# A change to a kernel

A Trainium2 kernel in Tile for eight cores. Each change is traced through the code before it is run; then its result is given, and at the end why.

## The inputs

From the reference program:

~~~python
D_MODEL = 1024
BATCH = 1
SEQ = 256
DEPTH = 1
GRID_W = 64
CTX_LEN = 256
EPS = 1e-6
GLA_HEADS = 4
GLA_DK = 64
GLA_DV = 128
GLA_RANK = 16
GLA_TAU = 16.0
GLA_CHUNK = 64
GLA_QK_W = GLA_HEADS * GLA_DK
GLA_V_W = GLA_HEADS * GLA_DV
MLA_HEADS = 8
MLA_Q_RANK = 256
MLA_KV_RANK = 128
MLA_NOPE = 64
MLA_ROPE = 32
MLA_V = 64
MLA_QK = MLA_NOPE + MLA_ROPE
MLA_SCALE = MLA_QK ** -0.5
ROPE_BASE = 10000.0
Q_BLOCK = 128
N_EXPERTS = 32
TOP_K = 4
D_FF = 1024
SWIGLU_LIMIT = 7.0
SWIGLU_ALPHA = 1.702
IN_SPLITS = (GLA_QK_W, GLA_QK_W, GLA_V_W, GLA_V_W, GLA_RANK, GLA_RANK,
             MLA_Q_RANK, MLA_KV_RANK, MLA_ROPE, D_MODEL, D_MODEL)
D_IN = sum(IN_SPLITS)
kernel_name = "hybrid_gla_mla_moe_diffusion_block"
~~~

The reference program's inputs, by name, type and shape, before any split over the cores:

~~~text
x: bfloat16 [1, 256, 1024]
c: bfloat16 [1, 1024]
ctx: bfloat16 [1, 256, 1024]
c_ctx: bfloat16 [1024]
w_mod: bfloat16 [1, 1024, 6144]
b_mod: bfloat16 [1, 6144]
g_pre_mix: bfloat16 [1, 1024]
g_post_mix: bfloat16 [1, 1024]
g_pre_ffn: bfloat16 [1, 1024]
g_post_ffn: bfloat16 [1, 1024]
w_in: bfloat16 [1, 1024, 4032]
gla_w_a2_f: bfloat16 [1, 16, 256]
gla_b_a_f: bfloat16 [1, 256]
gla_w_a2_b: bfloat16 [1, 16, 256]
gla_b_a_b: bfloat16 [1, 256]
gla_g_norm: bfloat16 [1, 128]
mla_g_q: bfloat16 [1, 256]
mla_w_uq: bfloat16 [1, 256, 768]
mla_g_kv: bfloat16 [1, 128]
mla_w_uk: bfloat16 [1, 128, 512]
mla_w_uv: bfloat16 [1, 128, 512]
w_br_gla: bfloat16 [1, 512, 1024]
w_br_mla: bfloat16 [1, 512, 1024]
w_out: bfloat16 [1, 1024, 1024]
router_w: bfloat16 [1, 1024, 32]
router_b: bfloat16 [1, 32]
w_gate: bfloat16 [1, 32, 1024, 1024]
b_gate: bfloat16 [1, 32, 1024]
w_up: bfloat16 [1, 32, 1024, 1024]
b_up: bfloat16 [1, 32, 1024]
w_down: bfloat16 [1, 32, 1024, 1024]
b_down: bfloat16 [1, 32, 1024]
~~~

## The kernel

This version passes the check below. Parts that the changes do not touch are left out, as marked.

~~~python
import numpy as np
import ml_dtypes
import concourse.bass as bass
from concourse import mybir
DBG = False
DBGN = []
F32 = mybir.dt.float32
BF = mybir.dt.bfloat16
ACTF = mybir.ActivationFunctionType
OP = mybir.AluOpType
AX = mybir.AxisListType
G = [list(range(8))]
ALL = ("core_a", "core_b", "hbm")
EPS = 1e-6
GR = (9, 4, 4, 1)
WB = 26
WARM = 10
WARM2 = 3
INFL = 3
C = 128
def input_shard_spec():
    return {
        "c": (None, ALL),
        "c_ctx": (ALL,),
        "w_mod": (None, ALL, None),
        "gla_w_a2_f": (None, None, ("core_a", "core_b")),
        "gla_w_a2_b": (None, None, ("core_a", "core_b")),
        "gla_b_a_f": (None, ("core_a", "core_b")),
        "gla_b_a_b": (None, ("core_a", "core_b")),
        "gla_g_norm": (None, "hbm"),
        "mla_w_uq": (None, None, ALL),
        "mla_w_uk": (None, None, ALL),
        "mla_w_uv": (None, None, ALL),
        "w_br_gla": (None, None, ALL),
        "w_br_mla": (None, None, ALL),
        "w_out": (None, ALL, None),
        "w_gate": (None, ALL, None, None),
        "b_gate": (None, ALL, None),
        "w_up": (None, ALL, None, None),
        "b_up": (None, ALL, None),
        "w_down": (None, ALL, None, None),
        "b_down": (None, ALL, None),
    }
CN = ["ident", "Tf", "Tb", "Uf", "Ub", "Vf", "Vb", "ones", "iota", "one", "sel"]
def _consts():
    i = np.arange(128)
    s, t = i[:, None], i[None, :]
    same_chunk = (s // 64) == (t // 64)
    k = 1.0 / 16.0
    m = {}
    m["ident"] = (s == t) * 1.0
    m["Tf"] = ((s <= t) & same_chunk) * k
# ... lines 53 to 62 left out
        for pp in range(16):
# ... lines 64 to 69 left out
def _same():
    i = np.arange(128)
    return ((i[:, None] % 32) == (i[None, :] % 32)).astype(np.float32)
def _bsel():
    m = np.zeros((32, 4, 2, 128), np.float32)
    for j in range(4):
        for hf in range(2):
            for q in range(4):
                m[j * 8 + 2 * q + hf, j, hf, q * 32 : q * 32 + 32] = 1.0
    m = m.reshape(32, 1024)
    return np.concatenate([m, m]).astype(ml_dtypes.bfloat16)
# ... lines 81 to 94 left out
def _pairmask():
    m = np.zeros((8, 8), np.float32)
    for r in range(8):
        m[r, 2 * (r // 2)] = 1.0
        m[r, 2 * (r // 2) + 1] = 1.0
    return m
def kernel(tc, ins, outs):
    nc = tc.nc
    V, S, T, P = nc.vector, nc.scalar, nc.tensor, nc.gpsimd
# ... lines 104 to 109 left out
    def dbg(name, ap):
        if DBG:
            d = nc.dram_tensor("dbg_" + name, list(ap.shape), ap.dtype)
            DBGN.append("dbg_" + name)
            nc.scalar.dma_start(out=d[:] if hasattr(d, "__getitem__") else d, in_=ap)
# ... lines 115 to 117 left out
    ORD = mybir.EngineType
    with st:
        st.enter_context(tc.manual_schedule(engines={ORD.SP}))
        wp = st.enter_context(tc.sbuf_pool(name="wp", bufs=WB))
        pp = st.enter_context(tc.sbuf_pool(name="pers", bufs=1))
        ps = st.enter_context(tc.psum_pool(name="ps", bufs=8))
        def psum(shape, dt=F32):
            return ps.tile(shape, dt, tag="b", name="psb")
        S.preload_act_table_set("natural_log_exp_and_others")
        cst = pp.tile([128, len(CN) * 128], BF, name="cst")
        K = {n: cst[:, i * 128 : (i + 1) * 128] for i, n in enumerate(CN)}
        def after(a, b):
            tc.add_manual_dep(
                a.ins, b.ins.name,
                mybir.DependencyInfo(mybir.DependencyClass.NoSync, mybir.DependencyReason.DATA),
                reason="order on the engine",
            )
        def gate_on(d, trig, why="leaves the DMA queues to the exchange"):
            tc.add_manual_dep(
                d.ins, trig.ins.name,
                mybir.DependencyInfo(mybir.DependencyClass.Sync, mybir.DependencyReason.DATA),
                reason=why,
            )
        wt = {}
        stream = []
        def gu_stream(e):
            for h in range(4):
                stream.append(("w_gate", e, h))
                stream.append(("w_up", e, h))
        def d_stream(e):
            for h in range(4):
                stream.append(("w_down", e, h))
        gu_stream(0)
        for e in range(3):
            gu_stream(e + 1)
            d_stream(e)
        d_stream(3)
        issued = []
        def feed(n, trig=None):
            for i_ in range(n):
                if not stream:
                    return
                k, e, h = stream.pop(0)
                w = wp.tile([128, 8, 256], BF, tag="w", name="w")
                src = ins[k][0, e].rearrange("(k p) f -> p k f", p=128)
                d = nc.sync.dma_start(out=w[:], in_=src[:, :, h * 256 : h * 256 + 256])
                if trig is not None and i_ == 0:
                    gate_on(d, trig)
                if len(issued) >= INFL:
                    gate_on(d, issued[-INFL], "bounded number of weight loads in flight")
                issued.append(d)
                wt[(k, e, h)] = w
        vec = pp.tile([128, 96], F32, name="vec")
        mod2 = pp.tile([128, 32], F32, name="mod2")
        bc = pp.tile([128, 4, 256], F32, name="bc")
        bgu = pp.tile([128, 64], F32, name="bgu")
        bdn = pp.tile([4, 1024], BF, name="bdn")
        same = pp.tile([128, 128], F32, name="same")
        X = pp.tile([128, 2, 1024], BF, name="X")
        x1 = pp.tile([128, 256], F32, name="x1")
        cw = pp.tile([128, 2, 4], F32, name="cw")
        ones1 = pp.tile([1, 128], BF, name="ones1")
        V.memset(ones1[:], 1.0)
        zrow = pp.tile([1, 512], BF, name="zrow")
        epsc = pp.tile([128, 1], F32, name="epsc")
        V.memset(epsc[:], EPS)
        lnsc = pp.tile([128, 1], F32, name="lnsc")
        V.memset(lnsc[:], float(np.log(96.0 ** -0.5)))
        mx = ExitStack()
        mp = mx.enter_context(tc.sbuf_pool(name="mix", bufs=1))
        ax = ExitStack()
        ap_ = ax.enter_context(tc.sbuf_pool(name="early", bufs=1))
        xin = ap_.tile([128, 4, 1024], BF, name="xin")
        hxT = mp.tile([128, 8, 512], BF, name="hxT")
        oK2, oQ, oK, oV, oG, oL, oZ = 0, 64, 128, 192, 256, 320, 448
        W = mp.tile([128, 8, 704], BF, name="W")
        wm = ap_.tile([128, 2048], BF, name="wm")
        wm2 = mp.tile([128, 4096], BF, name="wm2")
        vst = ap_.tile([128, 128], BF, name="vst")
        vst2 = pp.tile([64, 128], BF, name="vst2")
        wbr = pp.tile([128, 8, 128], BF, name="wbr")
        wout = pp.tile([128, 1024], BF, name="wout")
        rw = pp.tile([128, 8, 32], BF, name="rw")
        rb = pp.tile([1, 32], BF, name="rb")
        xown = pp.tile([128, 256], BF, name="xown")
        cc2 = mp.tile([128, 2], BF, name="cc2")
        nc.sync.dma_start(out=cc2[:, 0:1], in_=ins["c"][0].unsqueeze(1))
        nc.sync.dma_start(out=cc2[:, 1:2], in_=ins["c_ctx"][:].unsqueeze(1))
        nc.sync.dma_start(out=wm[:], in_=ins["w_mod"][0][:, 0:2048])
        for b in range(2):
            nc.sync.dma_start(out=xin[:, 2 * b : 2 * b + 2, :], in_=ins["x" if b == 0 else "ctx"][0].rearrange("(b p) d -> p b d", p=128))
        nc.scalar.dma_start(out=cst[:, 0:128], in_=cst_d[:, 0:128])
        V.memset(vst[:], 0.0)
        r0 = 0
        VO = {}
        for nm, n in (("b_mod", 48), ("g_pre_mix", 8), ("mla_g_q", 2), ("mla_g_kv", 1), ("g_post_mix", 8), ("g_pre_ffn", 8), ("g_post_ffn", 8)):
            nc.scalar.dma_start(out=vst[r0 : r0 + n, :], in_=ins[nm][0].rearrange("(a b) -> a b", b=128))
            VO[nm] = r0
            r0 += n
        warm = ap_.tile([128, 512], BF, name="warm")
# ... lines 218 to 221 left out
        ec = mp.tile([128, 2], F32, name="ec")
        S.activation(ec[:], cc2[:], ACTF.Exp, scale=-1.0)
        V.tensor_scalar(ec[:], ec[:], 1.0, None, OP.add)
        V.reciprocal(ec[:], ec[:])
        scl = mp.tile([128, 2], BF, name="scl")
        V.tensor_tensor(scl[:], cc2[:], ec[:], OP.mult)
        pmod = psum([128, 32])
        for j in range(16):
            T.matmul(pmod[:, 2 * j : 2 * j + 2], wm[:, j * 128 : j * 128 + 128], scl[:], start=True, stop=True)
        m1 = mp.tile([128, 32], F32, name="m1")
        V.tensor_copy(m1[:], pmod[:])
        m1a = mp.tile([128, 8, 32], F32, name="m1a")
        def gather(dst, src, pat="R p f -> S p R f", srcs=None, form="repeat", dsts=None):
            dsts = dsts or [dst]
            with tc.collective(replica_groups=G, shared_outs=dsts, sems=1) as cc:
                (r,) = cc.sems
                inc = 0
                for (d_, s_, *p_) in srcs or [(dst, src)]:
                    pt_ = p_[0] if p_ else pat
                    inc += cc.remote_dma_broadcast_einops(d_, s_, remote_sem=r, sizes={"b": 2} if "(b p)" in pt_ else None, **{form: pt_})
                cc.wait_inc(r, inc, acquire=dsts)
            return cc.last_trigger
# ... lines 244 to 247 left out
        def wld(o, n, src):
            d = nc.sync.dma_start(out=W[:, :, o : o + n], in_=win[:, :, src])
            if o == oL:
                gate_on(d, trig1)
# ... lines 252 to 262 left out
        wa2 = mp.tile([128, 128], BF, name="wa2")
# ... lines 264 to 268 left out
        wuq = mp.tile([128, 2, 96], BF, name="wuq")
        nc.gpsimd.dma_start(out=wuq[:], in_=ins["mla_w_uq"][0].rearrange("(k p) c -> p k c", p=128))
        wuk = mp.tile([128, 64], BF, name="wuk")
        nc.gpsimd.dma_start(out=wuk[:], in_=ins["mla_w_uk"][0])
        wuv = mp.tile([128, 64], BF, name="wuv")
        nc.gpsimd.dma_start(out=wuv[:], in_=ins["mla_w_uv"][0])
        rope = mp.tile([128, 2, 256], F32, name="rope")
        nc.sync.dma_start(out=rope[64:96].rearrange("p a b -> p (a b)"), in_=rope_d[:])
        gn = mp.tile([128, 64], BF, name="gn")
        nc.gpsimd.dma_start(out=gn[:], in_=ins["gla_g_norm"][0:1, :].to_broadcast([128, 64]))
        pm = mp.tile([128, 8], F32, name="pm")
# ... lines 280 to 283 left out
        bsel = pp.tile([64, 4, 2, 128], BF, name="bsel")
        late = [
            (wbr[0:64, :, :], ins["w_br_gla"][0].rearrange("(k p) c -> p k c", p=64)),
            (wbr[64:128, :, :], ins["w_br_mla"][0].rearrange("(k p) c -> p k c", p=64)),
            (wout[:], ins["w_out"][0]),
            (bsel[:].rearrange("p a b c -> p (a b c)"), bsel_d[:]),
            (vst2[0:32, :], ins["b_gate"][0].rearrange("e (f p) -> (e f) p", p=128)),
            (vst2[32:64, :], ins["b_up"][0].rearrange("e (f p) -> (e f) p", p=128)),
            (same[:], same_d[:]),
        ]
        for q in range(4):
            for b in range(2):
                late.append((
                    xown[q * 32 + b * 16 : q * 32 + b * 16 + 16, :],
                    ins["x"][0][bass.ds(pid * 16 + b * 128, 16), q * 256 : q * 256 + 256],
                ))
# ... lines 300 to 302 left out
        def late_loads(n):
            for _ in range(min(n, len(late))):
                o_, i_ = late.pop(0)
                nc.sync.dma_start(out=o_, in_=i_)
# ... lines 307 to 310 left out
        modc = mp.tile([128, 32], F32, name="modc")
        V.tensor_reduce(modc[:], m1a[:].rearrange("p r f -> p f r"), AX.X, OP.add)
        bm = vec[:, 0:16].unsqueeze(2).to_broadcast([128, 16, 2])
        V.tensor_tensor(modc[:].rearrange("p (j x) -> p j x", x=2), modc[:].rearrange("p (j x) -> p j x", x=2), bm, OP.add)
        avec = mp.tile([128, 8, 2], F32, name="avec")
        gpm = vec[:, VO["g_pre_mix"] : VO["g_pre_mix"] + 8]
        V.scalar_tensor_tensor(avec[:], modc[:, 16:32].rearrange("p (j x) -> p j x", x=2), 1.0, gpm.unsqueeze(2).to_broadcast([128, 8, 2]), OP.add, OP.mult)
        dbg("modc", modc[:])
        ss = mp.tile([128, 4], F32, name="ss")
        junk = ap_.tile([128, 1024], BF, name="junk")
        junk2 = ap_.tile([128, 1024], BF, name="junk2")
        for b in range(4):
            if b % 2 == 0:
                S.activation(junk[:], xin[:, b, :], ACTF.Square, accum_out=ss[:, b : b + 1])
            else:
                V.scalar_tensor_tensor(junk2[:], xin[:, b, :], 1.0, xin[:, b, :], OP.mult, OP.mult, accum_out=ss[:, b : b + 1])
        rstd = mp.tile([128, 4], F32, name="rstd")
        def rsq(out, in_, n):
            S.activation(out, in_, ACTF.Ln, scale=1.0 / n, bias=epsc[0 : out.shape[0], :])
            S.activation(out, out, ACTF.Exp, scale=-0.5)
        dg = ap_.tile([128, 4, 128], BF, name="dg")
        for i in range(2):
            rsq(rstd[:, 2 * i : 2 * i + 2], ss[:, 2 * i : 2 * i + 2], 1024.0)
            for b in (2 * i, 2 * i + 1):
                V.tensor_scalar(dg[:, b, :], K["ident"], rstd[:, b : b + 1], None, OP.mult)
        for kt in range(8):
            pt = psum([128, 512])
            for b in range(4):
                T.matmul(pt[:, b * 128 : b * 128 + 128], xin[:, b, kt * 128 : kt * 128 + 128], dg[:, b, :], start=True, stop=True)
            V.tensor_scalar(hxT[:, kt, 0:256], pt[:, 0:256], avec[:, kt, 0:1], modc[:, 2 * kt : 2 * kt + 1], OP.mult, OP.add)
            S.activation(hxT[:, kt, 256:512], pt[:, 256:512], ACTF.Identity, scale=avec[:, kt, 1:2], bias=modc[:, 2 * kt + 1 : 2 * kt + 2])
        dbg("hxT", hxT[:])
# ... lines 343 to 351 left out
        gp_ = gx.enter_context(tc.sbuf_pool(name="mid", bufs=1, reuse_waits="tile"))
        order.enter_context(tc.manual_schedule(engines={ORD.SP, ORD.PE, ORD.DVE, ORD.Activation}))
        zaT = gp_.tile([128, 512], BF, name="zaT")
        P.memset(zaT[96:128, :], 1.0)
        S.activation(zaT[64:96, :], plat[64:96, :], ACTF.Copy)
        lsrc = mp.tile([48, 512], BF, name="lsrc")
        V.tensor_copy(lsrc[:], plat[0:48, :])
        krT = gp_.tile([128, 512], BF, name="krT")
        S.activation(krT[64:96, :], plat[96:128, :], ACTF.Copy)
        latT = gp_.tile([128, 2, 256], BF, name="latT")
        ckvT = gp_.tile([128, 512], BF, name="ckvT")
# ... lines 363 to 373 left out
        for b in range(4):
            T.matmul(pl[:, b * 128 : b * 128 + 128], zaT[64:128, b * 128 : b * 128 + 128], wa2[64:128, :], start=True, stop=True)
        la = gp_.tile([128, 4, 128], BF, name="la")
        lt = gp_.tile([128, 512], F32, name="lt")
# ... lines 378 to 380 left out
        zt = gp_.tile([128, 4, 128], BF, name="zt")
        gate = gp_.tile([128, 2, 64], F32, name="gate")
        zgs = gp_.tile([128, 2, 64], F32, name="zgs")
# ... lines 384 to 387 left out
        qT = gp_.tile([128, 256], BF, name="qT")
        kT = gp_.tile([128, 256], BF, name="kT")
# ... lines 390 to 396 left out
        for j in range(32):
            T.matmul(pmod2[:, j : j + 1], wm2[:, j * 128 : j * 128 + 128], scl[:, 0:1], start=True, stop=True)
        m2 = gp_.tile([128, 32], F32, name="m2")
        V.tensor_copy(m2[:], pmod2[:])
        m2a = pp.tile([128, 8, 32], F32, name="m2a")
# ... lines 402 to 411 left out
        for b in range(2):
            for d, tn in ((0, "Tf"), (1, "Tb")):
                T.matmul(pc[d * 64 : d * 64 + 64, b * 128 : b * 128 + 128], la[:, b, d * 64 : d * 64 + 64], K[tn], start=True, stop=True)
        pr = psum([128, 512])
        def rmm(ob, d, srcs):
            for i, (mn, sb) in enumerate(srcs):
                T.matmul(pr[:, ob * 128 + d * 64 : ob * 128 + d * 64 + 64], K[mn], la[:, sb, d * 64 : d * 64 + 64], start=i == 0, stop=i == len(srcs) - 1)
# ... lines 419 to 425 left out
        er = gp_.tile([128, 4, 2, 64], F32, name="er")
        S.activation(er[:].rearrange("p a b c -> p (a b c)"), pr[:], ACTF.Exp)
        ecum = gp_.tile([128, 256], F32, name="ecum")
        einv = gp_.tile([128, 256], F32, name="einv")
        S.activation(ecum[:], pc[:], ACTF.Exp)
        S.activation(einv[:], pc[:], ACTF.Exp, scale=-1.0)
        kend = gp_.tile([128, 4, 2, 64], BF, name="kend")
        V.tensor_tensor(kend[:], er[:], zt[:, :, 0:64].unsqueeze(2).to_broadcast([128, 4, 2, 64]), OP.mult)
        prot = psum([128, 256])
        T.matmul(prot[64:96, :], K["sel"][64:96, 64:96], krT[64:96, 0:256], start=True, stop=True, tile_position=(64, 64))
        t1r = gp_.tile([128, 256], F32, name="t1r")
        t2r = gp_.tile([128, 256], F32, name="t2r")
        t3r = gp_.tile([128, 256], F32, name="t3r")
        t4r = gp_.tile([128, 256], F32, name="t4r")
        qdec = gp_.tile([128, 256], BF, name="qdec")
        kinv = gp_.tile([128, 256], BF, name="kinv")
# ... lines 442 to 444 left out
        wuqg = gp_.tile([128, 2, 96], BF, name="wuqg")
        wuqr = gp_.tile([128, 2, 2, 2, 8], BF, name="wuqr")
# ... lines 447 to 452 left out
        wkv = gp_.tile([128, 2, 64], BF, name="wkv")
# ... lines 454 to 459 left out
        for b in range(2):
            for o in range(2):
                T.matmul(pds[o][:, b, :], kend[o * 64 : o * 64 + 64, b].rearrange("p d c -> p (d c)"), zt[o * 64 : o * 64 + 64, b, 64:128], start=True, stop=True)
        sqkv = gp_.tile([128, 512], BF, name="sqkv")
        V.tensor_tensor(sqkv[:], ckvT[:], ckvT[:], OP.mult)
        sqq = gp_.tile([128, 2, 256], BF, name="sqq")
        V.tensor_tensor(sqq[:], latT[:], latT[:], OP.mult)
        pk = psum([64, 512])
        T.matmul(pk[:], wkv[:, 0, :], ckvT[:], start=True, stop=True)
        pq = psum([128, 256])
        pqr = psum([128, 256])
# ... lines 471 to 474 left out
        pstk = psum([128, 512])
        T.matmul(pstk[:], K["one"], sqkv[:], start=True, stop=True)
        pstq = psum([128, 260])
        for hh in range(2):
            T.matmul(pstq[:, 0:256], K["one"], sqq[:, hh, :], start=hh == 0, stop=hh == 1)
        for b in range(4):
            T.matmul(pstq[:, 256 + b : 257 + b], sqkv[:, b * 128 : b * 128 + 128], K["one"][:, 0:1], start=True, stop=True)
        rkv = gp_.tile([128, 512], F32, name="rkv")
        rsq(rkv[:], pstk[:], 128.0)
        rq = gp_.tile([96, 256], F32, name="rq")
        S.activation(rq[:], pstq[0:96, 0:256], ACTF.Ln, scale=1.0 / 256.0, bias=epsc[0:96, :])
        S.activation(rq[:], rq[:], ACTF.Exp, scale=-0.5, bias=lnsc[0:96, :])
        rkt = gp_.tile([128, 4], F32, name="rkt")
        rsq(rkt[:], pstq[:, 256:260], 128.0)
        V.tensor_tensor(t3r[64:96, :], pq[64:96, :], rope[64:96, 0, :], OP.mult)
        V.tensor_tensor(t4r[64:96, :], pqr[64:96, :], rope[64:96, 1, :], OP.mult)
        V.tensor_tensor(t3r[64:96, :], t3r[64:96, :], t4r[64:96, :], OP.add)
        zs = gp_.tile([128, 2, 256], F32, name="zs")
        pz = psum([128, 2, 256])
# ... lines 494 to 496 left out
        zmg = pp.tile([128, 2, 256], F32, name="zmg")
        def softplus(z, t):
            S.activation(t, z, ACTF.Abs)
            S.activation(t, t, ACTF.Exp, scale=-1.0)
            S.activation(t, t, ACTF.Ln, bias=1.0)
        def logsig(z, t):
            return V.scalar_tensor_tensor(t, z, 0.0, t, OP.min, OP.subtract)
        sf = gp_.tile([128, 4, 64], F32, name="sf")
        sb_ = gp_.tile([128, 4, 64], BF, name="sb_")
        V.tensor_copy(sf[0:64, 0, :], psx[0:64, :])
        V.tensor_copy(sf[64:128, 3, :], psx[64:128, :])
        for i in range(3):
            n = i
            V.scalar_tensor_tensor(sf[0:64, n + 1, :], sf[0:64, n, :], ecum[0:64, n * 64 + 63 : n * 64 + 64], pds[n % 2][0:64, n // 2, :], OP.mult, OP.add)
            n = 3 - i
            V.scalar_tensor_tensor(sf[64:128, n - 1, :], sf[64:128, n, :], ecum[64:128, n * 64 : n * 64 + 1], pds[n % 2][64:128, n // 2, :], OP.mult, OP.add)
        S.activation(sb_[:], sf[:], ACTF.Copy)
        dbg("sf", sf[:])
        softplus(pz[:], zs[:])
        attF = gp_.tile([128, 2, 128], BF, name="attF")
        attB = gp_.tile([128, 2, 128], BF, name="attB")
        pas = []
        for d in range(2):
            pt = psum([128, 2, 128])
            for b in range(2):
                T.matmul(pt[:, b, :], kinv[d * 64 : d * 64 + 64, b * 128 : b * 128 + 128], qdec[d * 64 : d * 64 + 64, b * 128 : b * 128 + 128], start=True, stop=True)
            pas.append(pt)
        mkT = gp_.tile([96, 512], BF, name="mkT")
        mqT = gp_.tile([96, 256], BF, name="mqT")
        P.tensor_tensor(t1r[64:96, :], krT[64:96, 0:256], rope[64:96, 0, :], OP.mult)
        P.tensor_tensor(mkT[64:96, 0:256], t1r[64:96, :], t2r[64:96, :], OP.add)
        P.tensor_copy(mkT[64:96, 256:512], krT[64:96, 256:512])
        V.tensor_tensor(mkT[0:64, :], pk[:], rkv[0:64, :], OP.mult)
# ... lines 530 to 533 left out
        comb_o = pp.tile([128, 2, 128], BF, name="comb_o")
        pT = gp_.tile([128, 4, 256], BF, name="pT")
        rs = gp_.tile([128, 2], F32, name="rs")
        mxv = gp_.tile([128, 2], F32, name="mxv")
        psc = []
        for b in range(2):
            pscore = psum([128, 512])
            T.matmul(pscore[:], mqT[:, b * 128 : b * 128 + 128], mkT[:], start=True, stop=True)
            psc.append(pscore)
        po = psum([128, 2, 64])
        for b in range(2):
            T.matmul(po[:, b, :], attF[:, b, :], zt[:, b, 64:128], start=True, stop=False)
            T.matmul(po[:, b, :], attB[:, b, :], zt[:, b, 64:128], start=False, stop=False)
            for o in range(2):
                n = 2 * b + o
                T.matmul(po[o * 64 : o * 64 + 64, b, :], qdec[:, n * 64 : n * 64 + 64], sb_[:, n, :], start=False, stop=True)
        gss = gp_.tile([128, 2], F32, name="gss")
        junkg = gp_.tile([128, 64], BF, name="junkg")
        for b in range(2):
            S.activation(junkg[:], po[:, b, :], ACTF.Square, accum_out=gss[:, b : b + 1])
        gssa = gp_.tile([128, 8, 2], F32, name="gssa")
        gather(gssa[:], gss[:])
        pv2 = psum([128, 4, 64])
        for b in range(4):
            T.matmul(pv2[:, b, :], ckvT[:, b * 128 : b * 128 + 128], wkv[:, 1, :], start=True, stop=True)
        og = gp_.tile([128, 2, 64], F32, name="og")
        S.activation(og[:], po[:], ACTF.Copy)
        gt = gp_.tile([128, 2, 64], F32, name="gt")
        softplus(zgs[:], gt[:])
        logsig(zgs[:], gt[:])
        zgg = gp_.tile([128, 2, 64], F32, name="zgg")
        P.tensor_tensor(zgg[:], zgs[:], gn[:].unsqueeze(1).to_broadcast([128, 2, 64]), OP.mult)
        pes = []
        for b in range(2):
            V.tensor_reduce(mxv[:, b : b + 1], psc[b][:], AX.X, OP.max, negate=True)
        for b in range(2):
            pe = gp_.tile([128, 512], BF, name="pe%d" % b)
            S.activation(pe[:], psc[b][:], ACTF.Exp, bias=mxv[:, b : b + 1], accum_out=rs[:, b : b + 1])
            pes.append(pe)
        dbg("og", og[:])
        dbg("mqT", mqT[:])
        dbg("mkT", mkT[:])
        mv = gp_.tile([128, 4, 64], BF, name="mv")
        V.tensor_tensor(mv[:], pv2[:], rkt[:].unsqueeze(2).to_broadcast([128, 4, 64]), OP.mult)
        gs = gp_.tile([128, 2, 8], F32, name="gs")
        V.tensor_tensor(gs[:], gssa[:].rearrange("p r b -> p b r"), pm[:].unsqueeze(1).to_broadcast([128, 2, 8]), OP.mult)
        gr = gp_.tile([128, 2], F32, name="gr")
        V.tensor_reduce(gr[:], gs[:], AX.X, OP.add)
        rsq(gr[:], gr[:], 128.0)
        S.activation(gate[:], gt[:], ACTF.Exp)
        pts = []
# ... lines 585 to 595 left out
            for kb in range(4):
                T.matmul(pom[:, b, :], pT[:, kb, b * 128 : b * 128 + 128], mv[:, kb, :], start=kb == 0, stop=kb == 3)
        for b in range(2):
            V.scalar_tensor_tensor(comb_o[:, b, 0:64], og[:, b, :], gr[:, b : b + 1], gate[:, b, :], OP.mult, OP.mult)
        for b in range(2):
            V.tensor_scalar(comb_o[:, b, 64:128], pom[:, b, :], rs[:, b : b + 1], None, OP.mult)
        dbg("comb_o", comb_o[:])
        osrc = pp.tile([128, 256], BF, name="osrc")
        pt = psum([128, 256], BF)
        for b in range(2):
            T.transpose(pt[:, b * 128 : b * 128 + 128], comb_o[:, b, :], K["ident"])
        V.tensor_copy(osrc[:], pt[:])
        oall = pp.tile([128, 8, 256], BF, name="oall")
        gather(oall[:], osrc[:])
        pw_ = psum([128, 512])
        for i in range(WARM2):
            T.matmul(pw_[:], K["ident"], cst[:, 0:512], start=i == 0, stop=i == WARM2 - 1)
        V.tensor_reduce(mod2[:], m2a[:].rearrange("p r f -> p f r"), AX.X, OP.add)
        after_o = V.tensor_tensor(mod2[:], mod2[:], vec[:, 16:48], OP.add)
        feed(GR[1], after_o)
        V.tensor_tensor(mod2[:, 0:8], mod2[:, 0:8], vec[:, VO["g_post_mix"] : VO["g_post_mix"] + 8], OP.mult)
        V.scalar_tensor_tensor(mod2[:, 16:24], mod2[:, 16:24], 1.0, vec[:, VO["g_pre_ffn"] : VO["g_pre_ffn"] + 8], OP.add, OP.mult)
        V.tensor_tensor(mod2[:, 24:32], mod2[:, 24:32], vec[:, VO["g_post_ffn"] : VO["g_post_ffn"] + 8], OP.mult)
        mhl = pp.tile([128, 2, 32], BF, name="mhl")
        V.tensor_copy(mhl[:, 0, :], mod2[:])
        V.tensor_tensor(mhl[:, 1, :], mod2[:], mhl[:, 0, :], OP.subtract)
        logsig(pz[:], zs[:])
        S.activation(zmg[:], zs[:], ACTF.Exp)
        gx.close()
        mx.close()
        ox = ExitStack()
        op_ = ox.enter_context(tc.sbuf_pool(name="outp", bufs=1, reuse_waits="tile"))
        prow = psum([64, 128], BF)
        T.transpose(prow[:], mhl[:].rearrange("p a b -> p (a b)"), K["ident"])
        mrow = pp.tile([64, 128], BF, name="mrow")
        V.tensor_copy(mrow[:], prow[:])
        for jj in range(2):
            pb = psum([128, 2, 256])
            for j2 in range(2):
                for hf in range(2):
                    T.matmul(pb[:, j2, hf * 128 : hf * 128 + 128], bsel[:, jj * 2 + j2, hf, :], mrow[:], start=True, stop=True)
            V.tensor_copy(bc[:, jj * 2 : jj * 2 + 2, :], pb[:])
        pv3 = psum([128, 64], BF)
        T.transpose(pv3[:], vst2[:], K["ident"][0:64, 0:64])
        pA = psum([128, 256])
        pB = psum([128, 256])
        for R in range(8):
            T.matmul(pA[:], wbr[0:64, R, :], oall[0:64, R, :], start=R == 0, stop=R == 7)
        for R in range(8):
            T.matmul(pB[:], wbr[64:128, R, :], oall[64:128, R, :], start=R == 0, stop=R == 7)
        mA = op_.tile([128, 256], F32, name="mA")
        mB = op_.tile([128, 256], F32, name="mB")
        mT = op_.tile([128, 256], BF, name="mT")
        V.tensor_tensor(mA[:], pA[:], zmg[:, 0, :], OP.mult)
        for b in range(2):
            bs = slice(b * 128, b * 128 + 128)
            V.tensor_tensor(mB[:, bs], pB[:, bs], zmg[:, 1, bs], OP.mult)
            V.tensor_tensor(mT[:, bs], mA[:, bs], mB[:, bs], OP.add)
        ysrc = op_.tile([128, 2, 1024], BF, name="ysrc")
        for b in range(2):
            for hf in range(2):
                py = psum([128, 512])
                T.matmul(py[:], mT[:, b * 128 : b * 128 + 128], wout[:, hf * 512 : hf * 512 + 512], start=True, stop=True)
                if hf:
                    S.activation(ysrc[:, b, 512:1024], py[:], ACTF.Copy)
                else:
                    V.tensor_copy(ysrc[:, b, 0:512], py[:])
        V.tensor_copy(bgu[:, 0:32], pv3[:, 0:32])
        after_y = V.tensor_scalar(bgu[:, 32:64], pv3[:, 32:64], 1.0, None, OP.add)
        dbg("mod2", mod2[:])
        yall = op_.tile([128, 2, 1024], BF, name="yall")
        def scatter(dst, src):
            return gather(dst, src, pat="R (S p) b d -> S (R p) b d", form="rearrange")
        scatter(yall[:], ysrc[:])
        feed(GR[2], after_y)
        def tok_sum(src):
            o = psum([128, 256])
            for q in range(4):
                for b in range(2):
                    T.matmul(o[q * 32 : q * 32 + 32, :], K["sel"][:, b * 32 : b * 32 + 32], src[:, b, q * 256 : q * 256 + 256], start=b == 0, stop=b == 1, tile_position=(0, q * 32))
            return o
        def row_rstd(src, pool, nm):
            j_ = pool.tile([128, 256], F32, name="j" + nm)
            a_ = pool.tile([128, 1], F32, name="a" + nm)
            S.activation(j_[:], src, ACTF.Square, accum_out=a_[:])
            p_ = psum([128, 1])
            T.matmul(p_[:], same[:], a_[:], start=True, stop=True)
            r_ = pool.tile([128, 1], F32, name="r" + nm)
            rsq(r_[:], p_[:], 1024.0)
            return r_
        yo = tok_sum(yall)
        t1 = op_.tile([128, 256], F32, name="t1")
        V.tensor_tensor(t1[:], yo[:], bc[:, 0, :], OP.mult)
        r1 = row_rstd(yo[:], op_, "n1")
        V.scalar_tensor_tensor(x1[:], t1[:], r1[:], xown[:], OP.mult, OP.add)
        dbg("x1", x1[:])
        t2 = op_.tile([128, 256], F32, name="t2")
        V.tensor_tensor(t2[:], x1[:], bc[:, 2, :], OP.mult)
        r2 = row_rstd(x1[:], op_, "n2")
        h2 = op_.tile([128, 256], BF, name="h2")
        V.scalar_tensor_tensor(h2[:], t2[:], r2[:], bc[:, 1, :], OP.mult, OP.add)
        dbg("h2", h2[:])
        srcs = [(X[:, :, q * 256 : q * 256 + 256], h2[q * 32 : q * 32 + 32, :]) for q in range(4)]
        gather(X[:], None, pat="R (b p) f -> S (R p) b f", srcs=srcs)
        h2T = op_.tile([128, 2, 128], BF, name="h2T")
        pt = psum([128, 2, 128], BF)
        for hf in range(2):
            T.transpose(pt[:, hf, :], h2[:, hf * 128 : hf * 128 + 128], K["ident"])
        after_x = V.tensor_copy(h2T[:], pt[:])
        feed(GR[3], after_x)
        plg = psum([32, 32])
        T.matmul(plg[:], ones1[:, 0:32], rb[:], start=True, stop=False)
        for kt in range(8):
            q, hf = kt // 2, kt % 2
            T.matmul(plg[:], h2T[:, hf, q * 32 : q * 32 + 32], rw[:, kt, :], start=False, stop=kt == 7)
        pw_ = psum([128, 512])
        for i in range(WARM):
            T.matmul(pw_[:], K["ident"], cst[:, 0:512], start=i == 0, stop=i == WARM - 1)
        lg = plg
        mx8 = op_.tile([32, 8], F32, name="mx8")
        V.max(mx8[:], lg[:])
        nm1 = op_.tile([32, 1], F32, name="nm1")
        V.tensor_scalar(nm1[:], mx8[:, 0:1], -1.0, None, OP.mult)
        eg = op_.tile([32, 32], F32, name="eg")
        last_exp = S.activation(eg[:], lg[:], ACTF.Exp, bias=nm1[:])
        em = op_.tile([32, 32], F32, name="em")
        es = op_.tile([32, 1], F32, name="es")
        V.scalar_tensor_tensor(em[:], lg[:], mx8[:, 3:4], eg[:], OP.is_ge, OP.mult, accum_out=es[:])
        V.reciprocal(es[:], es[:])
        cw_s = op_.tile([32, 32], F32, name="cw_s")
        V.tensor_scalar(cw_s[:], em[:], es[:], None, OP.mult)
        after_cw = V.memset(zrow[:], 0.0)
        gather(cw[:], cw_s[:], pat="R (b p) (S e) -> S (R p) b e", form="rearrange")
        feed(48, after_cw)
        dbg("cw", cw[:])
        pre = S.preload_act_table(ACTF.Sigmoid)
        after(pre, last_exp)
        ox.close()
        order.close()
        ep = st.enter_context(tc.sbuf_pool(name="moe", bufs=1, reuse_waits="tile"))
        mask = ep.tile([128, 2, 4], BF, name="mask")
        V.tensor_scalar(mask[:], cw[:], 0.0, None, OP.is_gt)
        pcnt = psum([1, 4])
        for b in range(2):
            T.matmul(pcnt[:], K["one"][:, 0:1], mask[:, b, :], start=b == 0, stop=b == 1)
        ppos = psum([128, 2, 4])
        T.matmul(ppos[:, 0, :], K["Vb"], mask[:, 0, :], start=True, stop=True)
        T.matmul(ppos[:, 1, :], K["ones"], mask[:, 0, :], start=True, stop=False)
        T.matmul(ppos[:, 1, :], K["Vb"], mask[:, 1, :], start=False, stop=True)
        cnt = ep.tile([1, 4], mybir.dt.int32, name="cnt")
        V.tensor_scalar(cnt[:], pcnt[:], float(C), 1.0, OP.min, OP.max)
        why = "clamped just above"
        cmx = ep.tile([1, 1], mybir.dt.int32, name="cmx")
        cmf = ep.tile([1, 1], F32, name="cmf")
        V.tensor_reduce(cmf[:], pcnt[:], AX.X, OP.max)
        V.tensor_copy(cmx[:], cmf[:])
        pos = ep.tile([128, 2, 4], F32, name="pos")
        mneg = ep.tile([128, 2, 4], F32, name="mneg")
        V.tensor_scalar(mneg[:], mask[:], -1024.0, 1024.0, OP.mult, OP.add)
        V.scalar_tensor_tensor(pos[:], ppos[:], 16.0, mneg[:], OP.mult, OP.add)
        sl = ep.tile([128, 2, 4, C], BF, name="sl")
        slw = ep.tile([128, 2, 4, C], BF, name="slw")
        def onehot(e):
            for b in range(2):
                o_ = V.tensor_scalar(sl[:, b, e, :], K["iota"], pos[:, b, e : e + 1], None, OP.is_equal)
            return o_
        oh1 = [onehot(e) for e in range(2)][0]
        shp = []
# ... lines 764 to 774 left out
        Xg = ep.tile([128, 4, 8, C], BF, name="Xg")
        ovl, (over,) = nc.values_load_multi_w_load_instructions(cmx[:], engines=[ORD.PE, ORD.DVE, ORD.Activation, ORD.Pool, ORD.SP], min_val=0, max_val=256, skip_runtime_bounds_check_because="a count of 256 tokens")
        ovi = {i_.ins.engine: i_ for i_ in ovl}
        def gather_tok(e):
            for hf in range(2):
                pg = psum([128, 4, 128])
                for k4 in range(4):
                    kt = hf * 4 + k4
                    for b in range(2):
                        m = T.matmul(pg[:, k4, :].shape_from_register(tsh[e]), X[:, b, kt * 128 : kt * 128 + 128], sl[:, b, e, :].shape_from_register(tsh[e]), start=b == 0, stop=b == 1)
                        after(m, tmv)
                        if e == 2:
                            after(m, ovi[ORD.PE])
                if hf:
                    for k2 in range(2):
                        i_ = S.activation(Xg[:, e, 4 + 2 * k2 : 6 + 2 * k2, :].shape_from_register(ash[4 + e]), pg[:, 2 * k2 : 2 * k2 + 2, :].shape_from_register(ash[4 + e]), ACTF.Copy)
                        after(i_, amv)
                        if e == 2:
                            after(i_, ovi[ORD.Activation])
                else:
                    for k2 in range(2):
                        i_ = V.tensor_copy(Xg[:, e, 2 * k2 : 2 * k2 + 2, :].shape_from_register(vsh[4 + e]), pg[:, 2 * k2 : 2 * k2 + 2, :].shape_from_register(vsh[4 + e]))
                        after(i_, vmv)
                        if e == 2:
                            after(i_, ovi[ORD.DVE])
        for e in range(2):
            gather_tok(e)
        for e in range(2):
            onehot(e + 2)
        for e in range(4):
            for b in range(2):
                P.tensor_scalar(slw[:, b, e, :], sl[:, b, e, :], cw[:, b, e : e + 1], None, OP.mult)
        cwb = ep.tile([128, 2, 4], BF, name="cwb")
        V.tensor_copy(cwb[:], cw[:])
        cwT = ep.tile([4, 256], BF, name="cwT")
        pt = psum([4, 256], BF)
        for b in range(2):
            T.transpose(pt[:, b * 128 : b * 128 + 128], cwb[:, b, :], K["ident"])
        V.tensor_copy(cwT[:], pt[:])
        ab = ep.tile([128, 2, 4, 256], BF, name="ab")
        mall = [ep.tile([128, 2, 256], BF, name="mall%d" % q) for q in range(4)]
        accp = [psum([128, 2, 256]) for q in range(4)]
        def acc_init():
          for q in range(4):
            T.matmul(accp[q][:].rearrange("p b d -> p (b d)"), zrow[:, 0:128], zrow[:], start=True, stop=False)
            for b in range(2):
                T.matmul(accp[q][:, b, :], cwT[:, b * 128 : b * 128 + 128], bdn[:, q * 256 : q * 256 + 256], start=False, stop=False)
        swT = ep.tile([128, 4, 256], BF, name="swT")
        def scat_mat(e):
            pt = psum([128, 256], BF)
            for b in range(2):
                T.transpose(pt[:, b * 128 : b * 128 + 128], slw[:, b, e, :], K["ident"])
            V.tensor_copy(swT[:, e, :], pt[:])
        acts = [ep.tile([128, 8, C], BF, name="act%d" % i) for i in range(2)]
        gus = []
        for q in range(2):
            t_ = (ep.tile([128, 2, 2, C], BF, name="gu%d" % q), ep.tile([128, 2, C], BF, name="sg%d" % q), ep.tile([128, 2, C], F32, name="uf%d" % q))
            P.memset(t_[1][:], 0.0)
            P.memset(t_[0][:], 0.0)
            gus.append(t_)
        def send_q(cc, q):
            return cc.remote_dma_broadcast_einops(mall[q][:], ab[:, :, q, :], remote_sem=cc.sems[q], rearrange="R (S p) b d -> S (R p) b d")
        inc5_ = []
        def down(e, act, cc5):
            Y = ep.tile([128, 1024], BF, name="Y%d" % (e % 2))
            def scat(q):
                yq = Y[:, q * 256 : q * 256 + 256]
                for b in range(2):
                    T.matmul(accp[q][:, b, :], swT[:, e, b * 128 : b * 128 + 128], yq, start=False, stop=e == 3 and b == 1)
                if e == 3:
                    V.tensor_copy(ab[:, 0, q, :], accp[q][:, 0, :])
                    S.activation(ab[:, 1, q, :], accp[q][:, 1, :], ACTF.Copy)
                    inc5_.append(send_q(cc5, q))
            for q in range(4):
                pd = psum([128, 256])
                w = wt[("w_down", e, q)]
                for f in range(8):
                    T.matmul(pd[:], act[:, f, :], w[:, f, :], start=f == 0, stop=f == 7)
                yq = Y[:, q * 256 : q * 256 + 256]
                if q % 2:
                    S.activation(yq, pd[:], ACTF.Copy)
                else:
                    V.tensor_copy(yq, pd[:])
                if q:
                    scat(q - 1)
            scat(3)
        def gate_up(e):
            act = acts[e % 2]
            for h in range(4):
                pgu = psum([128, 2, 2, C])
# ... lines 865 to 872 left out
                for i in range(2):
                    for f2 in range(2):
                        o = i * 32 + e * 8 + h * 2 + f2
                        if i == 0:
                            i_ = V.tensor_scalar(gu[:, 0, f2, :].shape_from_register(vsh[e]), pgu[:, 0, f2, :].shape_from_register(vsh[e]), bgu[:, o : o + 1], 7.0, OP.add, OP.min)
                            after(i_, vmv)
                        else:
                            i_ = S.activation(uf[:, f2, :].shape_from_register(ash[e]), pgu[:, 1, f2, :].shape_from_register(ash[e]), ACTF.Identity, bias=bgu[:, o : o + 1])
                            after(i_, amv)
                    if i == 0:
                        last_sig = S.activation(sg[:].shape_from_register(ash[4 + e]), gu[:, 0].shape_from_register(ash[4 + e]), ACTF.Sigmoid, scale=1.702)
                        after(last_sig, amv)
                i_ = V.tensor_scalar(gu[:, 1].shape_from_register(vsh[4 + e]), uf[:].shape_from_register(vsh[4 + e]), 8.0, -6.0, OP.min, OP.max)
                after(i_, vmv)
                V.tensor_tensor(gu[:, 1], gu[:, 1], gu[:, 0], OP.mult)
                V.tensor_tensor(act[:, 2 * h : 2 * h + 2, :], gu[:, 1], sg[:], OP.mult)
            return last_sig
        fw = [ep.tile([128, 8, 256], BF, name="fw%d" % i) for i in range(2)]
        posr = ep.tile([128, 2, 4], F32, name="posr")
        slr = ep.tile([128, 2, 2, C], BF, name="slr")
        Xr = ep.tile([128, 8, C], BF, name="Xr")
        swr = ep.tile([128, 256], BF, name="swr")
        actr = ep.tile([128, 8, C], BF, name="actr")
        def rest():
            V.tensor_scalar(posr[:], pos[:], float(C), None, OP.subtract)
            with tc.For_i(0, 4) as e:
                def load(i, k, h):
                    src = ins[k][0].rearrange("e (k p) f -> p (e k) f", p=128)
                    P.dma_start(out=fw[i][:], in_=src[:, bass.ds(e * 8, 8), bass.ds(h * 256, 256)])
                for b in range(2):
                    V.tensor_scalar(slr[:, 0, b, :], K["iota"], posr[:, b, bass.ds(e, 1)], None, OP.is_equal)
                    V.tensor_scalar(slr[:, 1, b, :], slr[:, 0, b, :], cw[:, b, bass.ds(e, 1)], None, OP.mult)
                for hf in range(2):
                    pg = psum([128, 4, 128])
                    for k4 in range(4):
                        kt = hf * 4 + k4
                        for b in range(2):
                            T.matmul(pg[:, k4, :], X[:, b, kt * 128 : kt * 128 + 128], slr[:, 0, b, :], start=b == 0, stop=b == 1)
                    V.tensor_copy(Xr[:, hf * 4 : hf * 4 + 4, :], pg[:])
                pt = psum([128, 256], BF)
                for b in range(2):
# ... lines 914 to 916 left out
                with tc.For_i(0, 4) as h:
# ... lines 918 to 923 left out
                    for i in range(2):
                        for f2 in range(2):
                            V.tensor_scalar(gu[:, i, f2, :], pgu[:, i, f2, :], bgu[:, bass.ds(e * 8 + h * 2 + (i * 32 + f2), 1)], 7.0 + i, OP.add, OP.min)
                    S.activation(sg[:], gu[:, 0], ACTF.Sigmoid, scale=1.702)
                    V.scalar_tensor_tensor(gu[:, 1], gu[:, 1], -6.0, gu[:, 0], OP.max, OP.mult)
                    V.tensor_tensor(actr[:, bass.ds(2 * h, 2), :], gu[:, 1], sg[:], OP.mult)
                yr = Xr[:].rearrange("p a c -> p (a c)")
# ... lines 931 to 943 left out
        for e in range(3):
            scat_mat(e)
            down(e, acts[e % 2], None)
            if e == 1:
                with tc.If(over > C):
# ... lines 949 to 955 left out
        with tc.collective(replica_groups=G, shared_outs=[m_[:] for m_ in mall], sems=4) as cc5:
            down(3, acts[1], cc5)
            for q in range(4):
                cc5.wait_inc(cc5.sems[q], inc5_[0], acquire=[mall[q][:]])
# ... lines 960 to 963 left out
        t3 = ep.tile([128, 256], F32, name="t3")
        V.tensor_tensor(t3[:], mo[:], bc[:, 3, :], OP.mult)
        r3 = row_rstd(mo[:], ep, "n3")
        fin = ep.tile([128, 256], BF, name="fin")
        V.scalar_tensor_tensor(fin[:], t3[:], r3[:], x1[:], OP.mult, OP.add)
        fo = [ep.tile([128, 2, 256], BF, name="fo%d" % q) for q in range(4)]
        with tc.collective(replica_groups=G, shared_outs=[f_[:] for f_ in fo], sems=4) as cc:
# ... lines 971 to 978 left out
~~~

## The check

Each version is built for the chip and then run in the instruction-level simulator with its race detector on. The run must end, and the outputs must be finite and agree with the reference within bounds. A version can fail by a data race, a semaphore race, a deadlock, NaN or inf, wrong values, a read of memory that it has not written, or a refusal by the build. The simulator fills memory that was never written with NaN and refuses most reads of bytes that still belong to an earlier tile. Tile gives a tile its slot at its first write; tiles of one tag take their slots in the order in which the code first writes them, while other ready work may be reordered; a deadlock over slots is found when the kernel is built.

## Change 1, to the kernel above

~~~diff
--- before.py
+++ after.py
@@ -178,6 +178,7 @@
         cw = pp.tile([128, 2, 4], F32, name="cw")
         ones1 = pp.tile([1, 128], BF, name="ones1")
         V.memset(ones1[:], 1.0)
+        acts = [pp.tile([128, 8, C], BF, name="act%d" % i) for i in range(2)]
         zrow = pp.tile([1, 512], BF, name="zrow")
         epsc = pp.tile([128, 1], F32, name="epsc")
         V.memset(epsc[:], EPS)
@@ -629,12 +630,6 @@
         T.transpose(prow[:], mhl[:].rearrange("p a b -> p (a b)"), K["ident"])
         mrow = pp.tile([64, 128], BF, name="mrow")
         V.tensor_copy(mrow[:], prow[:])
-        for jj in range(2):
-            pb = psum([128, 2, 256])
-            for j2 in range(2):
-                for hf in range(2):
-                    T.matmul(pb[:, j2, hf * 128 : hf * 128 + 128], bsel[:, jj * 2 + j2, hf, :], mrow[:], start=True, stop=True)
-            V.tensor_copy(bc[:, jj * 2 : jj * 2 + 2, :], pb[:])
         pv3 = psum([128, 64], BF)
         T.transpose(pv3[:], vst2[:], K["ident"][0:64, 0:64])
         pA = psum([128, 256])
@@ -668,6 +663,15 @@
             return gather(dst, src, pat="R (S p) b d -> S (R p) b d", form="rearrange")
         scatter(yall[:], ysrc[:])
         feed(GR[2], after_y)
+        for jj in range(2):
+            pb = psum([128, 2, 256])
+            for j2 in range(2):
+                for hf in range(2):
+                    T.matmul(pb[:, j2, hf * 128 : hf * 128 + 128], bsel[:, jj * 2 + j2, hf, :], mrow[:], start=True, stop=True)
+            V.tensor_copy(bc[:, jj * 2 : jj * 2 + 2, :], pb[:])
+        a4 = op_.tile([128, 4], F32, name="a4")
+        j4 = op_.tile([128, 256], F32, name="j4")
+        S.activation(j4[:], xown[:], ACTF.Square, accum_out=a4[:, 3:4])
         def tok_sum(src):
             o = psum([128, 256])
             for q in range(4):
@@ -686,12 +690,27 @@
         yo = tok_sum(yall)
         t1 = op_.tile([128, 256], F32, name="t1")
         V.tensor_tensor(t1[:], yo[:], bc[:, 0, :], OP.mult)
-        r1 = row_rstd(yo[:], op_, "n1")
+        jy = op_.tile([128, 256], F32, name="jy")
+        jt = op_.tile([128, 256], F32, name="jt")
+        S.activation(jy[:], yo[:], ACTF.Square, accum_out=a4[:, 0:1])
+        S.activation(j4[:], t1[:], ACTF.Square, accum_out=a4[:, 1:2])
+        V.scalar_tensor_tensor(jt[:], t1[:], 2.0, xown[:], OP.mult, OP.mult, accum_out=a4[:, 2:3])
+        p4 = psum([128, 4])
+        T.matmul(p4[:], same[:], a4[:], start=True, stop=True)
+        r1 = op_.tile([128, 1], F32, name="r1")
+        rsq(r1[:], p4[:, 0:1], 1024.0)
+        s4 = op_.tile([128, 4], F32, name="s4")
+        V.tensor_copy(s4[:], p4[:])
+        sx = op_.tile([128, 1], F32, name="sx")
+        V.scalar_tensor_tensor(sx[:], s4[:, 1:2], r1[:], s4[:, 2:3], OP.mult, OP.add)
+        V.scalar_tensor_tensor(sx[:], sx[:], r1[:], s4[:, 3:4], OP.mult, OP.add)
+        V.tensor_scalar(sx[:], sx[:], 0.0, None, OP.max)
         V.scalar_tensor_tensor(x1[:], t1[:], r1[:], xown[:], OP.mult, OP.add)
         dbg("x1", x1[:])
         t2 = op_.tile([128, 256], F32, name="t2")
         V.tensor_tensor(t2[:], x1[:], bc[:, 2, :], OP.mult)
-        r2 = row_rstd(x1[:], op_, "n2")
+        r2 = op_.tile([128, 1], F32, name="r2")
+        rsq(r2[:], sx[:], 1024.0)
         h2 = op_.tile([128, 256], BF, name="h2")
         V.scalar_tensor_tensor(h2[:], t2[:], r2[:], bc[:, 1, :], OP.mult, OP.add)
         dbg("h2", h2[:])
@@ -724,7 +743,9 @@
         V.reciprocal(es[:], es[:])
         cw_s = op_.tile([32, 32], F32, name="cw_s")
         V.tensor_scalar(cw_s[:], em[:], es[:], None, OP.mult)
-        after_cw = V.memset(zrow[:], 0.0)
+        V.memset(zrow[:], 0.0)
+        after_cw = V.memset(acts[0][:], 0.0)
+        V.memset(acts[1][:], 0.0)
         gather(cw[:], cw_s[:], pat="R (b p) (S e) -> S (R p) b e", form="rearrange")
         feed(48, after_cw)
         dbg("cw", cw[:])
@@ -825,7 +846,6 @@
             for b in range(2):
                 T.transpose(pt[:, b * 128 : b * 128 + 128], slw[:, b, e, :], K["ident"])
             V.tensor_copy(swT[:, e, :], pt[:])
-        acts = [ep.tile([128, 8, C], BF, name="act%d" % i) for i in range(2)]
         gus = []
         for q in range(2):
             t_ = (ep.tile([128, 2, 2, C], BF, name="gu%d" % q), ep.tile([128, 2, C], BF, name="sg%d" % q), ep.tile([128, 2, C], F32, name="uf%d" % q))
~~~

### Trace

1. Hunks in order.
   - `acts` (two [128,8,128] BF tiles, 2048 B per partition each) are declared in `pp` instead of `ep`.
   - The two-trip `jj` loop, which fills `bc` from `mrow` through PSUM tag "b", moves from before `pv3` to after `feed(GR[2], after_y)`.
   - New `op_` tiles `a4` and `j4` appear, with an ACT Square of `xown` into `a4[:, 3:4]`.
   - `row_rstd` for n1 and n2 gives way to `jy`, `jt`, `p4` [128,4], `r1`, `s4`, `sx` and `r2`.
   - Two memsets of `acts` are added on DVE, and `after_cw` becomes the first of them.
   - The `ep` declaration of `acts` goes.

2. Moved `bc` loop: are its inputs ready, and is `bc` written before it is read? `V.tensor_copy(mrow[:], prow[:])` stays earlier and `bsel` is a `pp` tile. Trip jj=0 writes `bc[:, 0:2]` and jj=1 writes `bc[:, 2:4]`. Each `pb` is 2·256·4 = 2048 B, one bank. The first reader is `V.tensor_tensor(t1[:], yo[:], bc[:, 0, :], OP.mult)`, after both copies. `bc[:, 2]`, `bc[:, 1]` and `bc[:, 3]` are read later still. No reader remains between the old place and the new one.

3. Can the later `pb` tiles block the eight slots of tag "b"? On PE the order is now prow, pv3, pA, pB, four py, pb, pb, yo, p4. `pv3` is drained by the two `bgu` instructions, pA and pB by mA and mB, and each py by its `ysrc` copy. All of these come before the `bc` copies. The first `pb` therefore waits only on readers already ahead of it, and no reader needs a later tile. The scatter of `ysrc` needs none of `bc`, and PE reaches the `yall` matmuls of `tok_sum` only after the `pb` matmuls. No cycle appears.

4. `xown`: who writes it before the new ACT read? The eight `late` entries cover q·32 + b·16, sixteen rows each, so rows 0–127 and all 256 columns. The calls that drain `late` are among left-out lines. None is printed after the scatter, and the old `x1` line read the same tile, so the loads are issued before this region. The earlier read carries its own tracked dependency on the DMA.

5. `a4`: are all four columns written before `T.matmul(p4[:], same[:], a4[:], ...)`? Column 3 comes from the `xown` Square, column 0 from the `yo` Square, column 1 from the `t1` Square and column 2 from the `jt` instruction. Every partition is covered. `j4` is written twice on ACT and never read as data. ACT and DVE write different columns, and Tile orders the matmul after both.

6. PSUM access: `yo` is read by DVE for `t1` and by ACT for `jy`. The Trainium skill's PSUM page says that even two reads from different engines on one bank and quadrant collide. Tile's bank-level dependencies serialize that pair. The same holds for `p4`, read by ACT in `rsq` and by DVE in `s4`. Every other DVE instruction here takes at most one tensor from PSUM, and the `sx` instructions use the SBUF copy `s4`.

7. Arithmetic: x1 = t1·r1 + xown, so the sum of squares is r1²·Σt1² + r1·2Σ(t1·xown) + Σxown². Column 2 carries the 2.0. The first `sx` line gives s1·r1 + s2, and the second gives that times r1 plus s3. `same` sums rows with equal index mod 32, which are the four quarters of a token, so each column holds a sum over 1024 elements. `rsq(r2[:], sx[:], 1024.0)` is then the old value to fp32 rounding. `OP.max` with 0 protects Ln, and `epsc` is added. All accumulators are F32.

8. Operands: `jt` has two SBUF tensor inputs starting at partition 0, as do the `sx` lines, with pointer scalar `r1` also at partition 0. Start quadrants match, so the VectorE hang condition is not met. The fp32 matmul into `p4` uses 16 B per partition. `rsq` takes `epsc[0:128, :]`.

9. Memsets of `acts`: does the gate close a circle? `feed(48, after_cw)` makes a weight load wait on a DVE memset that depends on nothing later. `zrow` is still written before `acc_init` reads it. The printed products fill all `C` columns of `act[:, 2 * h : 2 * h + 2, :]` over four trips, overwriting the zeros before `down` reads. No use of the name is printed between the old declaration and `gate_up`.

10. Space in the outp stage: the new tiles net about 1 KiB after `mx.close()`, which freed tens of KiB. The moe stage is neutral, since 4096 B move from `ep` to `pers`.

11. Space while mix and mid are open: does the extra 4096 B overflow? `wp` is 26·4096 = 106496. The printed `pers` tiles, with `acts`, come to about 36840. mix is about 33168 and mid about 39100. If all were reserved together, the sum is about 215604 against about 208 KiB, which would be over. Before the change it is about 211508, just inside.

12. Step 11 assumes every `pers` tile occupies its bytes from the start. Tile gives a slot at first write. `acts` is first written at its memset, after `mx.close()`, and `X`, `bc`, `x1`, `bgu`, `cw` and `mrow` are also first written after it or near it. Without those (4096+4096+1024+256+32+256) and `acts`, the mid-stage total is about 201700, inside the limit by some 11 KB. After mix and mid close, 36840 of `pers` and about 53000 of `ep` beside `wp` also fit. Whether the builder reserves a pool whole is not settled by the printed lines, so a refusal remains possible but not shown.

13. Weighing: dataflow, ordering, banks and algebra all close. The riskiest new access is `a4` read by the matmul after three ACT writes and one DVE write, closed by the four `accum_out` columns that precede it. The main open risk is the 4 KiB in `pers` at the mid-stage peak, which would show as a refusal by the build. The forecast is a pass, with that refusal as the alternative.

Verdict before the run: it passes the check (chance of passing: 68 in 100).

### Result

The version was refused by the build.

~~~text
ValueError: Not enough space for pool "mid" with 38.28125 kb per partition, max_allocated=0 in MemoryType.SB. There was 35.3125 kb per partition left
Pool allocated at kernel.py:410
~~~

## Trying a fix

Step 11 found this fault: the new 4096 B of `acts` in `pers` leave "mid" 35.3125 kb of the 38.28125 kb it needs, 2.96875 kb short. The repair must free that while keeping the early memsets, so `acts` needs a pool opened after `mx.close()`.

~~~diff
--- before.py
+++ after.py
@@ -179,5 +179,4 @@
         ones1 = pp.tile([1, 128], BF, name="ones1")
         V.memset(ones1[:], 1.0)
-        acts = [pp.tile([128, 8, C], BF, name="act%d" % i) for i in range(2)]
         zrow = pp.tile([1, 512], BF, name="zrow")
         epsc = pp.tile([128, 1], F32, name="epsc")
@@ -625,4 +624,6 @@
         gx.close()
         mx.close()
+        actp = st.enter_context(tc.sbuf_pool(name="actp", bufs=1, reuse_waits="tile"))
+        acts = [actp.tile([128, 8, C], BF, name="act%d" % i) for i in range(2)]
         ox = ExitStack()
         op_ = ox.enter_context(tc.sbuf_pool(name="outp", bufs=1, reuse_waits="tile"))
~~~

Returning 4 kb gives "mid" 39.3125 kb, 1.03125 kb above its need. The new pool opens below "outp" on the space that mix and mid gave back and stays open beside "moe", whose total is unchanged. Its memsets must wait for earlier tiles on those bytes, all last used before the scatter. A fault hidden by the refusal, in the new norm arithmetic or the shifted `yall`, is the remaining risk and looks small. Chance of passing: 88 in 100.

The patched version passed the check.

The run confirms that the build finds room and the check passes, not behaviour on a chip, since the patched version was not run on one. The patch cures the fault for the check and gives up no printed line of the change beyond the pool. "`acts` needs a pool" is too strong: `X`, 4096 B in `pers` and first written after `mx.close()`, could likely move instead. That the `acts` memsets help anything is not proven.

## Why change 1 failed

The rule, borne out by the message: an open pool takes its whole size, whenever its tiles are first written. `pers` stays open to the kernel's end, so it lies beneath "mid" with the weight slots and "mix".

Before the change `ep` held the two tiles. It opens after `gx.close()`, `mx.close()` and `ox.close()`, so they never lay beside "mid". The new `op_` tiles play no part, since "outp" opens after "mid" has closed.

On a chip. The build refuses this version, so no program exists and nothing reaches a chip.

The trace in hindsight. Step 11 had the right sum, about 215604 B against about 208 KiB. That is about 2,700 B over, while the message's shortage comes to 3040 B.

Step 12 discarded that sum with "Tile gives a slot at first write" and subtracted X, bc, x1, bgu, cw, mrow and `acts` to reach about 201700 B. A first write assigns a slot inside a pool; it does not shrink what the pool takes. Each of these tiles has its own name in a `bufs=1` pool, so each is a separate part of the pool's size. Whether pools are reserved whole was named as unsettled and then assumed false.

Step 11's own figure for the state before the change, 211508 B, was the hint: with its pools counted whole, the kernel already left less than 4096 B free at "mid". Step 10's remark that the moe stage is neutral holds, but the peak is at "mid". The patched version keeps that neutrality and takes the 4096 B away from the peak.

To carry over. When a tile with its own name moves from a pool opened late into a `bufs=1` pool opened earlier that is still open, add its full bytes to the peak at every pool opened in between, counting each open pool whole whatever the time of its tiles' first writes.
